# A change to a kernel

A Trainium2 kernel in raw Bass. Each change is traced through the code before it is run; then its result is given, and at the end why.

## The inputs

From the reference program:

~~~python
D_MODEL = 1024
BATCH = 1
SEQ = 512
DEPTH = 1
D_MIX = D_MODEL
CONV_CH = D_MIX // 2
CONV_WIDTH = 31
FOX_HEADS = 8
FOX_HEAD_DIM = 64
FOX_WIDTH = FOX_HEADS * FOX_HEAD_DIM
Q_BLOCK = 128
N_MEM = 256
MEM_HEADS = 4
MEM_HEAD_DIM = 128
MEM_INNER = MEM_HEADS * MEM_HEAD_DIM
D_FF = 4 * D_MODEL
EPS = 1e-6
NEG_INF = -1e30
IN_COLS = 2 * CONV_CH + 3 * FOX_WIDTH + FOX_HEADS
DEPTH_2 = 2
N_MIXERS = 2
N_MLA_LAYERS = (DEPTH_2 + 1) // N_MIXERS
N_HYENA_LAYERS = DEPTH_2 // N_MIXERS
MLA_HEADS = 8
QK_NOPE_DIM = 128
QK_ROPE_DIM = 64
V_HEAD_DIM = 128
Q_LORA_RANK = 384
KV_LORA_RANK = 256
MLA_IN_DIM = Q_LORA_RANK + KV_LORA_RANK + QK_ROPE_DIM
ROPE_THETA = 10000.0
HYENA_ORDER = 2
HYENA_EMB_DIM = 33
HYENA_FILTER_WIDTH = 64
HYENA_FAST_DECAY = 0.3
HYENA_SLOW_DECAY = 1.5
HYENA_TARGET = 1e-2
SHORT_CONV_WIDTH = 3
D_FF_2 = 2816
FFN_CONV_WIDTH = 3
NORM_EPS = 1e-5
RMS_EPS = 1e-6
DEEPNORM_ALPHA = (2.0 * DEPTH_2) ** 0.25
DEEPNORM_BETA = (8.0 * DEPTH_2) ** -0.25
def setup_inputs(seed=0):
    out = dict(first_inputs(seed))
    for name, value in second_inputs(seed + 1).items():
        if name != "x":
            out[name + "_2"] = value
    return out
def setup_inputs(seed=0):
    import zlib
    import numpy as np
    out = dict(_drawn_inputs(seed))
    spreads = {}
    factors = {'mla_g_q_2': 8.0,
     'mla_g_kv_2': 8.0,
     'hy_freq_2': 4.566,
     'hy_d_bias_2': 4.884,
     'ln1_b_2': 2.675}
    for name, (base, spread) in spreads.items():
        noise = np.random.default_rng([zlib.crc32(name.encode()), seed]).standard_normal(out[name].shape)
        drawn = base * np.exp(spread * noise) if base else spread * noise
        out[name] = __import__('jax').numpy.asarray(drawn.astype(out[name].dtype))
    for name, factor in factors.items():
        out[name] = (out[name] * factor).astype(out[name].dtype)
    return out
~~~

## The kernel

This version passes the check below. Parts that the changes do not touch are left out, as marked.

~~~python
from contextlib import ExitStack
import numpy as np
import concourse.bass as bass
from concourse import mybir
F = mybir.dt.float32
R = mybir.dt.float32r
I32 = mybir.dt.int32
ALU = mybir.AluOpType
ACT = mybir.ActivationFunctionType
AX = mybir.AxisListType.X
S = 512
D = 1024
# ... lines 13 to 82 left out
    def at(self, *name):
        if not self.final:
            return None, 0
        return self.value[name]
# ... lines 87 to 89 left out
    def wait_ge(self, sem, value):
        if self.eng is None or self.passed.get(id(sem), 0) >= value:
            return
        self.eng.wait_ge(sem, value)
        self.passed[id(sem)] = value
# ... lines 95 to 142 left out
        self.n, self.order, self.slot, self.before = n, [], {}, {}
# ... lines 144 to 146 left out
        self.before[name] = self.order[k - self.n] if k >= self.n else None
# ... lines 148 to 192 left out
def build(nc, t):
# ... lines 194 to 199 left out
    with es:
        psum = [es.enter_context(nc.psum_tensor(f"ps{i}", [128, 512], F)) for i in range(8)]
        acc, act_tile, dve_tile, pool_tile = sem("acc"), sem("act_tile"), sem("dve_tile"), sem("pool_tile")
# ... lines 203 to 214 left out
        up, at, now = V.up, V.at, V.now
# ... lines 216 to 361 left out
        def tensor_program(pe):
# ... lines 363 to 390 left out
            def column_sum(parts, nb=4, first=0):
                for group, ap, need, freed, done in parts:
                    ps = bank(*group) if group in begun else open_bank(*group, hold=True)
                    pe.wait_ge(*at(*need))
                    for b in range(nb):
                        ins = pe.mm(ps[:, b:b + 1], ap[:, blk(first + b)], ONE[:, 0:1], group not in begun and b == 0,
# ... lines 397 to 990 left out
        def scalar_program(act):
            done = [0]
            def weights(n):
                while done[0] <= min(n, len(CHUNKS) - 1):
                    i = done[0]
                    done[0] += 1
                    cols, s = CHUNKS[i][2], i % 2
                    act.wait_ge(*at("w_land", i))
                    if i >= 2 and i not in THIRD:
                        act.wait_ge(*at("w_used", i - 2))
                    act.copy(place(i)[0][:, 0:cols], W32[s][:, 0:cols]).then_inc(*up(w_high, ("w_high", i)))
# ... lines 1002 to 1436 left out
            rotated(0)
            mla_exp(0)
            mla_v(0)
            for p in range(4):
                mla_turned(2 * p)
                mla_exp(2 * p + 1)
                mla_out(2 * p)
                if p < 3:
                    nope(p + 1)
                    query(p + 1)
                    mla_k(p + 1)
                    rotated(p + 1)
                mla_turned(2 * p + 1)
                if p < 3:
                    mla_exp(2 * p + 2)
                mla_out(2 * p + 1)
                if p < 3:
                    mla_v(p + 1)
            def deep_square(d, k, c=None):
                p = tokens(c)
                act.wait_ge(*at("cx", d, k, *piece(c)))
                act.wait_ge(*at("tf", *ring.before["dc", d, k]))
                act.act(tmp("dc", d, k)[:, p], X[:, k, p], ACT.Square, ROOT_D).then_inc(*out(("dcq", d, k, *piece(c))))
            def deep(d, n):
                for k in {3: (0,), 4: (1, 2), 5: (3, 4), 6: (5, 6) if d % 2 else (5,), 7: (7,) if d % 2 else ()}.get(n, ()):
                    deep_square(d, k)
            def deep_root(d, c):
                v = SM[:, 24:28] if c is None else SM[:, 24 + 2 * c:26 + 2 * c]
                act.wait_ge(*at("var", d, c))
                act.act(v, v, ACT.Sqrt, 1.0, par("eps5")).then_inc(*out(("sd", d, c)))
            def deep_norm(d):
                b = ("ln1_b0", "", "ln1_b1")[d]
                deep_square(d, 6, 0)
                deep_square(d, 7, 0)
                deep_square(d, 6, 1)
                deep_root(d, 0)
                deep_square(d, 7, 1)
                for c in range(2):
                    p = tokens(c)
                    for k in range(1 - c, 8):
                        act.wait_ge(*at("xn", d, k, *piece(c)))
                        act.act(HH[:, k, p], X[:, k, p], ACT.Identity, 1.0, par(b, k)).then_inc(
                            *out(("hn", 4 + d, k, "hi", *piece(c))))
                        if k in POOL_LOW:
                            act.act(X[:, k, p], X[:, k, p], ACT.Identity, 1.0, par(b, k)).then_inc(
                                *out(("x1", d, k, *piece(c))))
                        if c == 0 and k == 4:
                            deep_root(d, 1)
            def deep_shift(d, k):
                b = ("ln1_b0", "ln2_b0", "ln1_b1")[d]
                act.wait_ge(*at("hn", 4 + d, k))
                act.act(X[:, k, :], X[:, k, :], ACT.Identity, 1.0, par(b, k)).then_inc(*out(("x1", d, k)))
            def deep_norm_whole(d, split):
                g, b = ("ln2_g0", "ln2_b0") if d == 1 else ("ln2_g1", "ln2_b1")
                deep_root(d, None)
                if not split:
                    act.wait_ge(*at("mu", d, None))
                    act.copy(RS[:], bank("mu", d, None)[:]).then_inc(*out(("mus",)))
                    act.wait_ge(*at("rstd", d, None))
                    act.copy(DG[:], bank("rstd", d, None)[:]).then_inc(*out(("rstds",)))
                for k in range(8):
                    act.wait_ge(*at("xn", d, k))
                    if split and k == 0:
                        continue
                    if split:
                        act.act(HH[:, k, :], X[:, k, :], ACT.Identity, 1.0, par(b, k)).then_inc(
                            *out(("hn", 4 + d, k, "hi")))
                        if k in POOL_LOW:
                            act.act(X[:, k, :], X[:, k, :], ACT.Identity, 1.0, par(b, k)).then_inc(*out(("x1", d, k)))
                    else:
                        act.act(X[:, k, :], X[:, k, :], ACT.Identity, par(g, k), par(b, k)).then_inc(*out(("x1", d, k)))
            def ffn(l):
                for c, n in enumerate(CH[f"up2_{l}"]):
                    weights(n + 1)
                    for i in (2 * c, 2 * c + 1):
                        act.wait_ge(*at(("fu", l), i))
                        if i >= 4:
                            act.wait_ge(*at("pad", l, i - 4))
                        else:
                            act.wait_ge(*at("pads", l))
# ... lines 1517 to 1522 stand in the diff
                            if i in (35, 37, 39):
                                down_high(("fd", l), (i - 35) // 2)
                            if 3 <= i < 11:
                                for k in (i - 3, i - 2):
                                    if k not in POOL_LOW:
                                        deep_shift(2 * l, k)
                roots_next()
                act.wait_ge(*at("pad", l, 43))
                down(("fd", l), CH[f"down2_{l}"], 22, lambda m: deep(2 * l + 1, m))
                deep_norm_whole(2 * l + 1, l == 0)
            roots_next()
            for c, n in enumerate(CH["mla_o"]):
                weights(n + 1)
                deep(0, 2 * c)
                deep(0, 2 * c + 1)
            act.wait_ge(*at("lo", 7))
            weights(CH["mla_o"][-1] + 2)
            deep_norm(0)
            ffn(0)
            def z_high(o, j):
                act.wait_ge(*at("tz", o, j))
                if o == 1:
                    act.wait_ge(*at("yh", 0, 7))
                p3 = bank("tz", o, j)[:].rearrange("p (a c) -> p a c", a=4)
                high(ZH[o][:, :, blk(j)], p3, ("zh", o, j))
            for c, n in enumerate(CH["hy_in"]):
                weights(n + 1)
                for i in (2 * c, 2 * c + 1):
                    act.wait_ge(*at("hy", i))
                    act.wait_ge(*at(*(("hyu", i - 2) if i >= 2 else ("hpads",))))
                    act.copy(PADH[i % 2][:, 1:513], bank("hy", i)[:]).then_inc(*out(("hpad", i), ("free", "hy", i)))
                    for k in {0: (0, 1), 1: (3, 5), 2: (7,)}.get(i, ()):
                        deep_shift(1, k)
                    if 11 <= i < 19:
                        z_high(0, i - 11)
            def y_high(o, k):
                act.wait_ge(*at("yf", o, k, 0))
                act.wait_ge(*at("yf", o, k, 1))
                if k >= 4:
                    act.wait_ge(*at("y_used", o, k - 4))
                elif k == 0:
                    act.wait_ge(*at(*(("zi", 0, 7) if o else ("hy", 23))))
                else:
                    act.wait_ge(*at("zf", o, 3, 1, 1))
                high(YH[o][k % 4][:], YF[o][:, k, :], ("yh", o, k))
            def hy_high(k):
                act.wait_ge(*at("z2", 1, k))
                act.wait_ge(*at("yh", 1, 7))
                act.copy(HYH[:, k, 0:256], VG[0][:, k, 0:256]).then_inc(*out(("hz", k, "hi1")))
                act.copy(HYH[:, k, 256:512], VG[0][:, k, 511:255:-1]).then_inc(*out(("hz", k, "hi2")))
            weights(CH["dft_i"][0])
            for o in range(2):
                for k in range(4):
                    y_high(o, k)
                if o:
                    weights(CH["hy_o"][0])
                for k in range(4, 8):
                    y_high(o, k)
                for m in range(8):
                    if o:
                        hy_high(m)
                    else:
                        z_high(1, m)
            for c, n in enumerate(CH["hy_o"]):
                weights(n + 1)
                deep(2, 2 * c)
                deep(2, 2 * c + 1)
            act.wait_ge(*at("z2", 1, 6))
            act.wait_ge(*at("z2", 1, 7))
            weights(CH["hy_o"][-1] + 2)
            deep_norm(2)
            ffn(1)
        def vector_program(dve):
            taps = [0]
            def out(*names):
                return up(dve_tile, *names)
            def weights(n):
                cols, s = CHUNKS[n][2], n % 2
                h = cols // 2
                dve.wait_ge(*at("w_high", n))
                dve.low(WL[s][:, h:cols], W32[s][:, h:cols], WH[s][:, h:cols]).then_inc(*up(w_low2, ("w_low2", n)))
# ... lines 1604 to 1638 left out
            def keep_first(n):
# ... lines 1640 to 1647 left out
                dve.cast(E0[c], bank("h", 0, o, 0, c)[0:1, :]).then_inc(*out(("first", o, c)))
# ... lines 1649 to 1809 left out
            def scaled_memory(first, last):
                for k in range(first, last + 1):
# ... lines 1812 to 2319 left out
        def pool_program(pool):
            done = [0]
            def weights(n):
                while done[0] <= min(n, len(CHUNKS) - 1):
                    i = done[0]
                    done[0] += 1
                    cols, s = CHUNKS[i][2] // (2 if i in SHARED else 1), i % 2
                    pool.wait_ge(*at("w_high", i))
                    step = 512 if i in PIECES else cols
                    for q in range(0, cols, step):
                        p = slice(q, q + step)
                        ins = pool.low(place(i)[1][:, p], W32[s][:, p], place(i)[0][:, p])
                    ins.then_inc(*up(w_low, ("w_low", i)))
# ... lines 2333 to 2360 left out
            pool.low(FL[:], F32[:], FH[:]).then_inc(*out(("wf_",)))
            for sgn in range(2):
                for c in range(2):
                    wp(sgn, 1, c)
                for c in range(2):
                    wp_low(sgn, 1, c)
            pool.wait_ge(*at("e011"))
            def add_up(dst, tile, n, need, name, freed=None, start=1):
                for k in range(start, n + 1):
                    if k > 1:
                        pool.wait_ge(*at(*name, k - 1))
                    pool.wait_ge(*at(*need, 0))
                    pool.wait_ge(*at(*need, k))
                    names = [("tf", *freed, i) for i in ((0, 1) if k == 1 else (k,))] if freed else []
                    pool.tt(dst, tile(0) if k == 1 else dst, tile(k), ALU.add).then_inc(*out((*name, k), *names))
            add_up(DG[:], lambda k: tmp("xs", k)[:], 7, ("xsq",), ("xacc",), ("xs",))
            weights(3)
            def gate(j):
                pool.wait_ge(*at("sig", j))
                pool.tt(tmp("sg", j)[:], tmp("sg", j)[:], RS[:], ALU.mult).then_inc(*out(("sgm", j)))
            gate(0)
            weights(4)
            gate(1)
            for k in range(28, 36):
                pool.wait_ge(*at("kd", k))
            pool.wait_ge(*at("f"))
            pool.fill(QA[:].bitcast(F), 1.0).then_inc(*out(("qa",)))
            pool.fill(KA[:].bitcast(F), 1.0).then_inc(*out(("ka",)))
            weights(5)
            gate(2)
            weights(6)
            gate(3)
            weights(12)
            pool.wait_ge(*at("msq"))
            for q in (4, 2, 1):
                pool.tt(MSQ[:, 0:q, :], MSQ[:, 0:q, :], MSQ[:, q:2 * q, :], ALU.add).then_inc(*out(("msum", q)))
                if q > 1:
                    pool.wait_ge(*at("msum", q))
            for j in range(1, 4):
                pool.wait_ge(*at("tap", j, 30))
                if j > 1:
                    pool.wait_ge(*at("cacc", j - 1))
                pool.tt(DG[:], CO[:, 0, :] if j == 1 else DG[:], CO[:, j, :], ALU.add).then_inc(*out(("cacc", j)))
            add_up(CO2[:, 0, :], lambda j: CO2[:, j, :], 3, ("csq",), ("c2acc",))
            weights(13)
            for k in range(8):
                pool.wait_ge(*at("hm", k, "hi"))
                pool.low(HML[:, k, :], tmp("mn", k)[:, 0:256], HMH[k]).then_inc(*out(("hm", k), ("tf", "mn", k)))
            def squares(s, name, start, end):
                add_up(DG[:], lambda n: tmp(name, n)[:], min(end, 5), ("ysq", s), ("yacc", s), (name,), start)
            def post(s, Y):
                for k in range(2, 8):
                    pool.wait_ge(*at("yn", s, k))
                    pool.tt(X[:, k, :], X[:, k, :], Y[:, k, :], ALU.add).then_inc(*out(("xr", s, k)))
            for c, n in enumerate(CH["w_out"]):
                weights(n + 1)
                squares(1, "y1", max(2 * c, 1), 2 * c + 1)
            weights(CH["w_mq"][0])
            post(1, Y1)
            for c, n in enumerate(CH["w_mo"]):
                weights(n + 1)
                squares(2, "y2", max(4 * c, 1), 4 * c + 3)
            weights(CH["w_mo"][-1] + 2)
            post(2, Y2)
            weights(CH["w_down"][-1])
            squares(3, "y3", 1, 5)
            weights(CH["w_down"][-1] + 2)
            post(3, Y3)
            weights(CH["mla_in"][1] + 1)
            add_up(DG[:], lambda n: tmp("cq", n)[:], 1, ("cqsq",), ("cqadd",), ("cq",))
            def deep(d, start, end):
                add_up(DG[:], lambda k: tmp("dc", d, k)[:], min(end, 5), ("dcq", d), ("qacc", d), ("dc", d),
                       max(start, 1))
            def deep_norm(d, ahead):
                weights(ahead)
                for c in range(2):
                    p = tokens(c)
                    for k in POOL_LOW:
                        pool.wait_ge(*at("x1", d, k, *piece(c)))
                        pool.low(HL[:, k, p], X[:, k, p], HH[:, k, p]).then_inc(*out(("hn", 4 + d, k, *piece(c))))
# ... lines 2441 to 2447 stand in the diff
                pool.wait_ge(*at("rstd", 2 * l, 1))
                for q in PADB:
                    pool.fill(q[:, 0:1], 0.0)
                for q in PADB:
                    ins = pool.fill(q[:, 513:514], 0.0)
                ins.then_inc(*out(("pads", l)))
            for n, (start, end) in zip(CH["mla_o"], ((0, -1), (0, 0), (1, 4), (5, 7))):
                weights(n + 1)
                deep(0, start, end)
            deep_norm(0, CH["mla_o"][-1] + 2)
            pads(0)
            weights(CH["down2_0"][-1] + 1)
            deep(1, 0, 7)
            deep_norm_whole(1, CH["down2_0"][-1] + 2)
            pool.wait_ge(*at("rstd", 1, None))
            for q in PADH:
                pool.fill(q[:, 0:1], 0.0)
            for q in PADH:
                ins = pool.fill(q[:, 513:514], 0.0)
            ins.then_inc(*out(("hpads",)))
            def z_turn(o, j, *need):
                a, b, tm = VG[0][:, j, 0:256], VG[0][:, j, 256:512], turning(o, j)
                pool.wait_ge(*at(*need))
                if o == 0:
                    pool.wait_ge(*at("tf", *ring.before["zt", o, j]))
                elif j >= 2:
                    pool.wait_ge(*at("tf", "zt", 1, j - 2))
                pool.tt(tm[:, 0:256], a, b, ALU.add)
                pool.tt(tm[:, 256:512], a, b, ALU.subtract).then_inc(*out(("zs", o, j)))
            for c, n in enumerate(CH["hy_in"]):
                weights(n + 1)
                for i in (2 * c, 2 * c + 1):
                    if 10 <= i < 18:
                        z_turn(0, i - 10, "hyu", i - 10)
            weights(CH["dft_i"][0])
            for o in range(2):
                for m, c in GROUPS[o]:
                    q = [tmp("q", o, m, c, i)[:] for i in range(4)]
                    pool.wait_ge(*at("yr", o, m, c))
                    if o == 1:
                        pool.wait_ge(*at("zi", 0, 7))
                    else:
                        pool.wait_ge(*at("hy", 23))
                    pool.tt(YF[o][:, 2 * m, half(c)], q[0], q[1], ALU.subtract).then_inc(
                        *out(("yf", o, 2 * m, c), ("tf", "q", o, m, c, 0), ("tf", "q", o, m, c, 1)))
                    pool.wait_ge(*at("yi", o, m, c))
                    pool.tt(YF[o][:, 2 * m + 1, half(c)], q[2], q[3], ALU.add).then_inc(
                        *out(("yf", o, 2 * m + 1, c), ("tf", "q", o, m, c, 2), ("tf", "q", o, m, c, 3)))
                if o:
                    weights(CH["hy_o"][0])
                for m in range(8):
                    if not gated_here(o, m):
                        pool.wait_ge(*at("zv", o, m))
                        pool.tt(VG[0][:, m, :], VG[0][:, m, :], VG[1 + o][:, m, :], ALU.mult).then_inc(
                            *out(("z2", o, m)))
                    if o == 0:
                        z_turn(1, m, "z2", 0, m)
            for n, (start, end) in zip(CH["hy_o"], ((0, -1), (0, 0), (1, 4), (5, 7))):
                weights(n + 1)
                deep(2, start, end)
            deep_norm(2, CH["hy_o"][-1] + 2)
            pads(1)
            weights(len(CHUNKS))
            deep(3, 0, 7)
            for k in (6, 7):
                pool.wait_ge(*at("mus"))
                pool.wait_ge(*at("cx", 3, k))
                pool.wait_ge(*at("dcq", 3, k))
                pool.wait_ge(*at("ds", 3, None))
                pool.tt(X[:, k, :], X[:, k, :], RS[:], ALU.subtract).then_inc(*out(("xm", 3, k)))
                pool.wait_ge(*at("xm", 3, k))
                pool.wait_ge(*at("rstds"))
                pool.tt(X[:, k, :], X[:, k, :], DG[:], ALU.mult).then_inc(*out(("xn", 3, k)))
        def sync_program(sp):
            def load(name, dst, src):
                sp.dma(dst, src).then_inc(*up(land[name], (name,), by=16))
            def weights(*chunks):
                for n in chunks:
                    name, i, cols = CHUNKS[n]
                    if n >= 2:
                        sp.wait_ge(*at("w_high", n - 2))
                        sp.wait_ge(*at("w_low", n - 2))
                        if n - 2 in SHARED:
                            sp.wait_ge(*at("w_low2", n - 2))
                    sp.dma(W32[n % 2][:, 0:cols], t[name][i]).then_inc(*up(w_land[n % 2], ("w_land", n), by=16))
# ... lines 2533 to 2536 left out
                        k = turn[0]
                        turn[0] += 1
                        sp.wait_ge(*at("stage", k))
                        sp.dma(KD[o, row + 2 * m, :, half(c)], staged(k)).then_inc(
                            *up(kd_stored[k % 4 if k < 28 else k - 24], ("kd", k), by=16))
            def store_first(o):
                for c in range(2):
                    sp.wait_ge(*at("first", o, c))
                    load(f"e0{o}{c}", t["ed"][o:o + 1, half(c)], E0[c])
            load("f1", SM[0:64, :], t["fsmall"])
            load("zf", TMP[1][0:33, :], t["zfeat"])
            load("fw", FW[:], t["fw_out"])
            load("dec", DEC[:], t["decay"])
            weights(0)
            load("idt", IDT[:], t["consts"][:, 0:128])
            load("mk", TMP[5][:, 0:128], t["consts"][:, 128:256])
            load("par", PAR[:], t["par"])
            load("wf", F32[:], t["win_f"][0])
            weights(1)
            for k in range(8):
                sp.dma(X[:, k, :], t["xt"][:, k, :]).then_inc(*up(land[f"x{k}"], ("x", k), by=16))
            store_first(0)
            weights(2)
            store_kd(0, 0, 4)
            weights(3)
            store_kd(0, 8, 1)
            store_kd(0, 1, 4)
            store_first(1)
            store_kd(1, 0, 4)
            store_kd(1, 8, 1)
            store_kd(1, 1, 4)
            for o in range(2):
                for c in range(2):
                    sp.wait_ge(*at(f"e0{o}{c}"))
            for k in range(24, 28):
                sp.wait_ge(*at("kd", k))
            load("e0", EB[:], t["ed"].rearrange("o (m p) -> (o m) p", p=128))
            weights(4, 5, 6)
            sp.wait_ge(*at("rs", 0))
            load("tri", DG[:], t["consts"][:, 256:768])
            sp.wait_ge(*at("nhi"))
            sp.wait_ge(*at("nlo"))
            sp.wait_ge(*at("qa"))
            sp.wait_ge(*at("ka"))
            for q, (dst, src, row) in enumerate([(QA, CHI, 0), (QA, CLO, 1), (KA, NHI, 2), (KA, NLO, 3)]):
                for g in range(2):
                    sp.dma(dst[row:row + 97:32, g, :].bitcast(F), src[4 * g:4 * g + 4, :].bitcast(F)).then_inc(
                        *up(land[f"aug{q}{g}"], ("aug", q, g), by=16))
            weights(*range(7, 15))
            sp.wait_ge(*at("qk", 7))
            load("mem", MX[:], t["memt"])
            weights(*range(15, 59))
            sp.wait_ge(*at("fs", 7, 3))
            load("swap", SWAP[:], t["consts"][:, 768:896])
            weights(59)
            sp.wait_ge(*at("rps", 3))
            load("pos", POSI[:], t["pos"])
            def load_kx(o):
                for k in (8, 9, 26, 27)[2 * o:2 * o + 2]:
                    sp.wait_ge(*at("kd", k))
                for i in (22, 23):
                    if o:
                        sp.wait_ge(*at("hyu", i))
                sp.dma(KX[o][:], KD[o, 8]).then_inc(*up(kx_land, ("kx", o), by=16))
            def load_kb(o, m):
                if o and m >= 2:
                    n = CH["dft_z"][0] if (CH["dft_z"][0] - m) % 2 == 0 else CH["dft_i"][0]
                    sp.wait_ge(*at("w_high", n))
                    sp.wait_ge(*at("w_low", n))
                    if n in SHARED:
                        sp.wait_ge(*at("w_low2", n))
                elif o:
                    sp.wait_ge(*at("kbu", 0, m + 2))
                elif m >= 2:
                    sp.wait_ge(*at("kbu", 0, m - 2))
                else:
                    sp.wait_ge(*at("xs"))
                for k in range(36):
                    sp.wait_ge(*at("kd", k))
                sp.dma(KB[rows(o, m)][:].rearrange("p (a c) -> p a c", a=2),
# ... lines 2617 to 2627 stand in the diff
            load_kb(0, 1)
            weights(*range(first + 7, CH["dft_i"][0] + 1))
            load_kb(0, 2)
            load_kb(0, 3)
            load_kx(1)
            load_kb(1, 0)
            load_kb(1, 1)
            load_kb(1, 2)
            load_kb(1, 3)
            sp.wait_ge(*at("kbu", 1, 0))
            sp.wait_ge(*at("kbu", 1, 1))
            load("xl", X[:], XD)
            for m in (2, 3):
                sp.wait_ge(*at("kbu", 1, m))
            weights(*range(CH["hy_o"][0], len(CHUNKS)))
            for k in range(8):
                sp.wait_ge(*at("x1", 3, k))
                load(f"out{k}", t["out"][:, k, :], X[:, k, :])
            for k in range(8):
                sp.wait_ge(*at(f"out{k}"))
        programs = (tensor_program, scalar_program, vector_program, pool_program, sync_program)
        for program in programs:
            program(Lane(None))
        V.restart()
        block = es.enter_context(nc.Block())
        @block.sync
        def _(e):
            sync_program(Lane(e))
        @block.gpsimd
        def _(e):
            pool_program(Lane(e))
        @block.scalar
        def _(e):
            scalar_program(Lane(e))
        @block.vector
        def _(e):
            vector_program(Lane(e))
        @block.tensor
        def _(e):
            tensor_program(Lane(e))
def layout(v):
    f32 = np.float32
    o = {}
    def cut(w, kt, mt):
        K, M = w.shape
        n = M // (128 * mt)
        return np.ascontiguousarray(w.reshape(kt, 128, n, mt * 128).transpose(2, 1, 0, 3).reshape(n, 128, -1))
    def rows(w, kk):
        K, N = w.shape
        return np.ascontiguousarray(w.reshape(K // (128 * kk), kk, 128, N).transpose(0, 2, 1, 3).reshape(-1, 128, kk * N))
    def pairs(a, b):
        K = a.shape[0]
        return np.stack([a.reshape(K, -1, 128), b.reshape(K, -1, 128)], 2).reshape(K, -1)
    w_in = v["w_in"][0]
    o["win_ag"] = cut(pairs(w_in[:, 512:1024], w_in[:, 0:512]), 8, 2)
    o["win_qk"] = cut(pairs(w_in[:, 1024:1536], w_in[:, 1536:2048]), 8, 2)
    o["win_v"] = rows(w_in[:, 2048:2560], 4)
    o["win_f"] = rows(w_in[:, 2560:2568], 8)
    o["w_out"] = cut(v["w_out"][0], 8, 2)
    o["w_mk"] = cut(v["w_mk"][0], 8, 2)
    o["w_mv"] = rows(v["w_mv"][0], 4)
    o["w_mq"] = cut(v["w_mq"][0], 8, 2)
    o["w_mo"] = cut(v["w_mo"][0], 4, 4)
    o["w_up"] = cut(v["w_up"][0], 8, 2)
    o["w_down"] = rows(v["w_down"][0], 2)
    mi = v["mla_w_in_2"][0]
    kr = mi[:, 640:704]
    o["mla_in"] = cut(np.concatenate([kr, kr, mi[:, 0:640]], 1), 8, 2)
    uq = v["mla_w_uq_2"][0].reshape(384, 8, 192)
    qn, q1, q2 = uq[:, :, 0:128], uq[:, :, 128:160], uq[:, :, 160:192]
    qr = np.concatenate([q1, q2], 2)
    uqp = np.concatenate([qn.reshape(384, 4, 256), qr.reshape(384, 4, 128)], 2)
    o["uq"] = cut(uqp.reshape(384, 1536), 3, 3)
    ukv = v["mla_w_ukv_2"][0].reshape(256, 4, 2, 256)
    ukp = np.concatenate([ukv[..., 0:128].reshape(256, 4, 256), ukv[..., 128:256].reshape(256, 4, 256)], 2)
    o["ukv"] = cut(ukp.reshape(256, 2048), 2, 4)
    o["mla_o"] = cut(v["mla_w_o_2"][0], 8, 2)
    o["hy_in"] = cut(v["hy_w_in_2"][0], 8, 2)
    o["hy_o"] = cut(v["hy_w_o_2"][0], 8, 2)
    for l in range(2):
# ... lines 2708 to 2796 left out
~~~

## The check

Each version is built for the chip and then run in the instruction-level simulator with its race detector on. The run must end, and the outputs must be finite and agree with the reference within bounds. A version can fail by a data race, a semaphore race, a deadlock, NaN or inf, wrong values, a read of memory that it has not written, or a refusal by the build. The simulator fills memory that was never written with NaN and refuses most reads of bytes that still belong to an earlier tile.

## Change 1, to the kernel above

~~~diff
--- before.py
+++ after.py
@@ -1517,6 +1517,8 @@
                         act.copy(PADB[i % 4][:, 1:513], bank(("fu", l), i)[:]).then_inc(
                             *out(("padded", l, i), ("free", ("fu", l), i)))
                         if i % 2:
+                            if i < 43:
+                                weights(n + 2)
                             act.wait_ge(*at("conv", l, i))
                             o = tmp("fu", l, i)[:]
                             act.act(o, o, ACT.Silu).then_inc(*out(("gate", l, i)))
@@ -2441,7 +2443,6 @@
             def deep_norm_whole(d, ahead):
                 weights(ahead)
                 for k in POOL_LOW:
-                    pool.wait_ge(*at("x1", d, k))
                     pool.wait_ge(*at("hn", 4 + d, k, "hi"))
                     pool.low(HL[:, k, :], X[:, k, :], HH[:, k, :]).then_inc(*out(("hn", 4 + d, k)))
             def pads(l):
@@ -2617,11 +2618,11 @@
                        KD[o, 2 * m:2 * m + 2].rearrange("a p c -> p a c")).then_inc(
                     *up(kb_land[rows(o, m)], ("kb", o, m), by=16))
             first = CH["hy_in"][0]
-            weights(*range(60, first + 3))
+            weights(*range(60, first + 4))
             for k in range(8):
                 sp.wait_ge(*at("x1", 1, k))
             load("xs", XD, X[:])
-            weights(*range(first + 3, first + 6))
+            weights(*range(first + 4, first + 6))
             load_kb(0, 0)
             load_kx(0)
             weights(first + 6)
~~~

### Trace

1. The diff, hunk by hunk.
 - Hunk 1, scalar `ffn`: for odd `i < 43`, `weights(n + 2)` goes in between the PADB copy and the wait on `("conv", l, i)`. It touches W32, the high weight places, `w_land`, `w_used` and `w_high`.
 - Hunk 2, pool `deep_norm_whole`: `pool.wait_ge(*at("x1", d, k))` is removed. The `("hn", 4 + d, k, "hi")` wait stays; the read is `X[:, k, :]`.
 - Hunk 3, sync: the load of chunk first+3 moves ahead of the eight `x1` waits and the store to `XD`.

2. Hunk 1, counts. At c=0, `weights(n + 1)` converts through n+1; at i=1 the new call converts n+2. At c=1 the top call asks for CH[c]+1, the same n+2 if the chunks are consecutive, and `done[0]` makes it a no-op. A middle trip, i=21, behaves alike. At i=41 it converts one past the last up chunk; i=43 is excluded. Total conversions and their order are unchanged.

3. Can hunk 1 deadlock? Conversion of n+2 waits on `w_land` n+2 and usually `w_used` n. The load of n+2 waits on `w_high` n, `w_low` n and possibly `w_low2` n, all needed before TensorE could use chunk n. At odd i scalar has already passed `at(("fu", l), i)`, the second product of chunk n, and has issued the copy that frees its bank. The line incrementing `w_used` is left out, but nothing printed makes it depend on the later Silu. No cycle appears.

4. Hunk 3, buffers. Chunk first+3 goes to `W32[(first+3) % 2]` after the waits on `w_high` first+1, `w_low` first+1 and, if shared, `w_low2` first+1. Those guard the slot wherever the call stands. X and XD are not touched by it.

5. Can hunk 3 block the `x1` waits? Scalar needs first+1 at hy_in c=0 and first+2 at c=1; both loads precede first+3. The late `deep_shift(1, k)` calls fall at i=0, 1 and 2, hence within c=0 and c=1. Chunk first+3 is needed at c=2. Pool's `w_low` first+1 comes from an earlier `weights` call, if down2_0 ends at first-1. The loop closes without waiting on itself.

6. Hunk 2, the writers. For d=1 scalar runs with `split` true. For each k from 1 it waits on `xn`, then issues `act.act(HH[:, k, :], X[:, k, :], ACT.Identity, 1.0, par(b, k))`, which increments `("hn", 5, k, "hi")`. For k in POOL_LOW it then issues `act.act(X[:, k, :], X[:, k, :], ...)`, an in-place bias add that increments `("x1", 1, k)`. The hy_in shifts cover k = 0, 1, 3, 5, 7, so POOL_LOW should hold 2, 4, 6.

7. Is the X write ordered before pool's read by the remaining wait? At k=2, pool passes on completion of the HH write and runs `pool.low(HL[:, 2, :], X[:, 2, :], HH[:, 2, :])`. The in-place write of `X[:, 2, :]` is the next scalar instruction, whose completion the `hi` count does not include. At k=4, `hi` covers the earlier k=2 write in scalar's strict FIFO, but not the write of `X[:, 4, :]`. At k=6 it is the same. The Trainium skill's overview states that engines run in parallel and order only through semaphores.

8. Does another wait cover it? `weights(ahead)` ends on `w_high` of CH["down2_0"][-1]+2. If scalar converted that chunk only after `deep_norm_whole(1, True)`, the wait would imply every `x1` of POOL_LOW. The body of scalar `down`, which decides this, is left out. The sibling stages convert two ahead before their norm: `weights(CH["mla_o"][-1] + 2)` precedes `deep_norm(0)`, and the hy_o case matches. Pool's own `hn` wait also gives no such order. Printed code shows no cover.

9. The consequence at k=2: scalar writes 128×512 floats of X while pool reads them. A read before the bias add would also give HL the value of X without bias minus a rounded biased HH, a wrong low part. The unordered pair itself is met first, and the race detector looks for exactly that.

10. Weighing. Hunks 1 and 3 only advance guarded weight traffic and close on `w_land`, `w_used`, `w_high` and `w_low`. Hunk 2 leaves the read of `X[:, k, :]` beside scalar's in-place write for k = 2, 4, 6. The only reservation is the unseen place where scalar converts the chunk ahead. The forecast is a data race on X in the pool's `deep_norm_whole(1, ...)`.

Verdict before the run: it fails with a data race (chance of passing: 10 in 100).

### Result

The version failed with a data race.

~~~text
RaceCondition: Single-core race (core 0)
READ(X_49) without proper synchronization with prior op WRITE(X_49) which is Activation instruction #829, but this READ is only synchronized with Activation instructions through #828.
Prior Instruction I-3326 : ACT Activation out=[dt.float32@X_49_set+1024:[[4096, 128], [1, 512]]] in=[dt.float32@X_49_set+1024:[[4096, 128], [1, 512]], dt.float32@PAR_70_set+575:[[627, 128], [1, 1]], 1, 0] func=ActivationFunctionType.Identity  update:S[act_tile]++1
Current Instruction I-1363 :  PL TensorTensor wait:S[act_tile]>=714 out=[dt.float32r@HL_108_set+1024:[[4096, 128], [1, 512]]] in=[dt.float32@X_49_set+1024:[[4096, 128], [1, 512]], dt.float32@HH_107_set+1024:[[4096, 128], [1, 512]]] op=AluOpType.subtract  update:S[pool_tile]++1
~~~

## Trying a fix

Step 7 found this. Offset 1024 is k=2 (2×512): Pool's I-1363 waits `S[act_tile]>=714`, reaching Activation #828; the in-place X write I-3326 is #829. The repair must wait on `x1`; Pool's `deep_norm` already waits on `x1` alone.

~~~diff
--- before.py
+++ after.py
@@ -2444,5 +2444,5 @@
                 weights(ahead)
                 for k in POOL_LOW:
-                    pool.wait_ge(*at("hn", 4 + d, k, "hi"))
+                    pool.wait_ge(*at("x1", d, k))
                     pool.low(HL[:, k, :], X[:, k, :], HH[:, k, :]).then_inc(*out(("hn", 4 + d, k)))
             def pads(l):
~~~

Scalar issues the HH write and then the X write for each k, both counting on `act_tile`, so the later `x1` count covers both operands and one wait still suffices. The passing kernel waited on `x1` first, after which its `hi` wait was skipped as already passed. No new cycle arises. The remaining risk is a fault in the moved weight conversions or load, hidden until now; steps 2 to 5 found none, though left-out lines limit that. Chance of passing: 88 in 100.

The patched version passed the check.

The patched version passed, so the run confirms that the `x1` wait alone orders Pool's read; it was not run on a chip. The patch cures the fault: one `act_tile` count covers both operands. Pool's waits here are then those that the passing kernel issued, so in effect the patch takes hunk 2 back. Hunks 1 and 3 stay, passing together but not tested one by one. No other printed place needs mending.

## Why change 1 failed

A count raised by a compute instruction of an engine that works in order, as Scalar does, covers the instruction that raised it and the compute instructions issued before it, not the one issued next. That engines run in parallel and are ordered only by semaphores comes from the Trainium skill's overview. Before the change the `x1` wait protected both reads; the `hi` wait behind it asked for a smaller count. On a chip Pool could read X before or during the bias add, giving a wrong low part `HL[:, 2, :]` (not run).

The trace in hindsight. Step 7 decided it. Step 8 rested on the left-out scalar `down` body; the message settles that doubt, since the wait inside `weights(ahead)` did not order the write before the read. Step 6 inferred POOL_LOW as 2, 4, 6 from the shifts; the message confirms only k=2. The patched version keeps hunks 1 and 3 and its run ended, so under this check the doubts of steps 3 and 5 about a hang close.

To carry over. When a wait is dropped because a neighbouring wait on the same engine remains, list every operand of the instruction behind it and check that the remaining count, or another wait, still orders the last write of each and, for an output, its last reads, particularly an in-place update issued just after the counted instruction.
